# A change to a kernel

A Trainium2 kernel in raw Bass. Each change is traced through the code before it is run; then its result is given, and at the end why.

## The inputs

From the reference program:

~~~python
D_MODEL = 1024
BATCH = 1
SEQ = 256
DEPTH = 1
DEC_BATCH = 8
DEC_SEQ = 16
PAST_LEN = 128
CHUNK = 64
HEAD_DIM = 64
H_A = 8
H_B = 8
D_A = H_A * 2 * HEAD_DIM
D_B = H_B * HEAD_DIM
BAND_CHUNKS = 8
REL_CLIP = 128
Q_BLOCK = 128
SPLITS = [D_A, 2 * D_A, 3 * D_A, 3 * D_A + D_B, 3 * D_A + 2 * D_B, 3 * D_A + 3 * D_B,
          3 * D_A + 3 * D_B + D_MODEL]
N_IN = 3 * D_A + 3 * D_B + 2 * D_MODEL
N_EXPERTS = 64
TOP_K = 8
N_GROUP = 8
TOPK_GROUP = 4
D_EXPERT = 256
ROUTED_SCALE = 2.5
EXPERT_BLOCK = 256
ALPHA = (2 * DEPTH) ** 0.25
BETA = (8 * DEPTH) ** -0.25
LN_EPS = 1e-5
NEG = -1e30
kernel_name = "streaming_diffattn_chunkband_moe_step"
~~~

The reference program's inputs, by name, type and shape:

~~~text
x_prompt: float32 [1, 256, 1024]
x_sample: float32 [8, 16, 1024]
cache_k_diff: float32 [1, 8, 128, 8, 2, 64]
cache_v_diff: float32 [1, 8, 128, 8, 128]
cache_k_band: float32 [1, 8, 128, 8, 64]
cache_v_band: float32 [1, 8, 128, 8, 64]
c_prompt: float32 [1, 1024]
c_sample: float32 [8, 1024]
w_ada: float32 [1, 1024, 6144]
b_ada: float32 [1, 6144]
w_in: float32 [1, 1024, 6656]
b_in: float32 [1, 6656]
lambda_q1: float32 [1, 64]
lambda_k1: float32 [1, 64]
lambda_q2: float32 [1, 64]
lambda_k2: float32 [1, 64]
subln_g: float32 [1, 128]
rel_bias: float32 [1, 8, 257]
p_a: float32 [1, 1024, 1024]
p_b: float32 [1, 512, 1024]
w_out: float32 [1, 1024, 1024]
ln1_g: float32 [1, 1024]
ln1_b: float32 [1, 1024]
w_router: float32 [1, 1024, 64]
e_bias: float32 [1, 64]
w1: float32 [1, 64, 1024, 256]
w3: float32 [1, 64, 1024, 256]
w2: float32 [1, 64, 256, 1024]
ws1: float32 [1, 1024, 256]
ws3: float32 [1, 1024, 256]
ws2: float32 [1, 256, 1024]
ln2_g: float32 [1, 1024]
ln2_b: float32 [1, 1024]
~~~

## The kernel

This version passes the check below. Parts that the changes do not touch are left out, as marked.

~~~python
from contextlib import ExitStack
import concourse.bass as bass
import concourse.mybir as mybir
import numpy as np
ALU = mybir.AluOpType
ACT = mybir.ActivationFunctionType
AX = mybir.AxisListType
F32 = mybir.dt.float32
F16 = mybir.dt.float16
I32 = mybir.dt.int32
U32 = mybir.dt.uint32
P = 128
D = 1024
KD = D // P
SEQ, NSEQ, NF, PAST = 256, 8, 16, 128
NC = 1 + NSEQ
NT = 3
# ... lines 18 to 24 left out
N_IN = 3 * DA + 3 * DB + 2 * D
CW = 512
E, TOPK, NG, TOPG, F = 64, 8, 8, 4, 256
SLOTS = 64
XB = (TOK * TOPK - 1) // SLOTS
NBLK = E + XB
# ... lines 31 to 40 left out
def layer_norm(dve, link, ln, out, x):
    stats, mv, rstd = ln.stats, ln.mv, ln.rstd
    for i in range(2):
        link(dve.bn_stats(stats[:, 6 * i:6 * i + 6], x[:, CW * i:CW * i + CW]))
    link(dve.bn_aggr(mv[:, :], stats[:, :]))
    dve.tensor_scalar(mv[:, 1:2], mv[:, 1:2], EPS, None, ALU.add).then_inc(ln.var_done, 1)
    ln.count += 1
    dve.wait_ge(ln.rstd_done, ln.count)
    link(dve.tensor_scalar(out, x, mv[:, 0:1], rstd[:, 0:1], ALU.subtract, ALU.mult))
def layer_norm_state(t, sb, sem, tag):
    ln = Shared()
    ln.stats, ln.mv, ln.rstd = sb("stats" + tag, [P, 12]), sb("mv" + tag, [P, 2]), sb("rstd" + tag, [P, 1])
    ln.power, ln.count = t.power, 0
    ln.var_done, ln.rstd_done = sem("var_done" + tag), sem("rstd_done" + tag)
    return ln
def rsqrts(pool, ln, *norms):
    for n in norms:
        pool.wait_ge(ln.var_done, n + 1)
        pool.tensor_tensor(ln.rstd[:, :], ln.mv[:, 1:2], ln.power[:, 0:1], ALU.pow).then_inc(ln.rstd_done, 1)
def make_link(eng, sem):
    count = [0]
    def link(ins):
        count[0] += 1
        ins.then_inc(sem, 1)
        eng.wait_ge(sem, count[0])
    return link
def conditioning(nc, t):
    PS = t.PS
    with ExitStack() as ctx:
        sb = lambda n, s, d=F32: ctx.enter_context(nc.sbuf_tensor(n, s, d))
        sem = t.phase_semaphore
        NA = 2 * D // CW
        c_rows = sb("c_rows", [NC, D])
# ... lines 74 to 76 left out
        shift = sb("shift", [P, 2, D])
        scale = sb("scale", [P, 2, D])
        u = sb("u", [P, NT, D])
        ln = layer_norm_state(t, sb, sem, "_1")
# ... lines 81 to 86 left out
        block = ctx.enter_context(nc.Block())
        @block.sync
        def _(sp):
            sp.dma_start(c_rows[0:1, :], t.c_prompt).then_inc(c_in, 16)
            sp.dma_start(c_rows[1:NC, :], t.c_sample).then_inc(c_in, 16)
            for j in range(4):
                src = t.b_ada.rearrange("l (c j n) -> l j c n", j=4, n=P)[:, j, 0:NA]
                sp.dma_start(b_q[32 * j:32 * j + 32], src.to_broadcast([32, NA, P])).then_inc(bada_in, 16)
            for i in range(NA):
                if i >= 2:
                    sp.wait_ge(ada_mm, i - 1)
                sp.dma_start(t.W[:, i % 2], t.w_ada[0].rearrange("(k p) n -> p k n", p=P)[:, :, CW * i:CW * i + CW]).then_inc(ada_in[i % 2], 16)
                if i == 1:
                    for n in range(2):
                        sp.dma_start(t.X[:, n], t.x_prompt[0, P * n:P * n + P]).then_inc(x_in, 16)
                    sp.dma_start(t.X[:, 2], t.x_sample.rearrange("b s d -> (b s) d")).then_inc(x_in, 16)
            sp.wait_ge(ada_ev, NA)
            for j in range(4):
                dst = t.mod.rearrange("r (c j n) -> r j c n", j=4, n=P)[:, j, 0:NA]
                sp.dma_start(dst, mod_q[32 * j:32 * j + NC]).then_inc(mod_out, 16)
            sp.wait_ge(mod_out, 64)
            t.load_mod(sp, shift, 0, mod_back)
            t.load_mod(sp, scale, 1, mod_back)
            for c in range(2):
                sp.dma_start(t.W[:, c], t.w_in[0].rearrange("(k p) n -> p k n", p=P)[:, :, CW * c:CW * c + CW]).then_inc(t.win_in[c], 16)
        @block.scalar
        def _(act):
            act.wait_ge(c_in, 32)
            act.activation(c_rows[:, :], c_rows[:, :], ACT.Silu).then_inc(silu_done, 1)
            for n in range(6):
                act.wait_ge(ut_mm, n + 1)
                tile, half = n // 2, n % 2
                act.copy(t.uT[:, 4 * half:4 * half + 4, P * tile:P * tile + P],
                         PS[:, 2 + n % 2].rearrange("p (k q) -> p k q", k=4)).then_inc(ut_ev, 1)
        @block.vector
        def _(dve):
            link = make_link(dve, dve_step)
            dve.memset(cT[:, :, :], 0.0).then_inc(ct_zero, 1)
            dve.wait_ge(ct_zero, 1)
            dve.wait_ge(ct_mm, 1)
            dve.tensor_copy(cT[:, :, 0:NC], PS[:, 0, 0:KD * NC].rearrange("p (k r) -> p k r", k=KD)).then_inc(ct_done, 1)
            dve.wait_ge(x_in, 48)
            for n in range(NT):
                layer_norm(dve, link, ln, u[:, n], t.X[:, n])
            dve.wait_ge(bada_in, 64)
            for i in range(NA):
                dve.wait_ge(ada_mm, i + 1)
                dve.tensor_tensor(mod_q[:, i], PS[:, i % 2, 0:P], b_q[:, i], ALU.add).then_inc(ada_ev, 1)
            dve.wait_ge(mod_back, 64)
            for n in range(NT):
                g = n // 2
                link(dve.scalar_tensor_tensor(u[:, n], scale[:, g], 1.0, u[:, n], ALU.add, ALU.mult))
                dve.tensor_tensor(u[:, n], u[:, n], shift[:, g], ALU.add).then_inc(u_done, 1)
        @block.gpsimd
        def _(pool):
            t.build_identity(pool)
            rsqrts(pool, ln, *range(NT))
        @block.tensor
        def _(pe):
            pe.wait_ge(t.ident_done, 2)
            pe.wait_ge(silu_done, 1)
            for k in range(KD):
                mm = pe.transpose(PS[:, 0, NC * k:NC * k + NC], c_rows[:, P * k:P * k + P], t.ident[0:NC, 0:NC])
            mm.then_inc(ct_mm, 1)
            pe.wait_ge(ct_done, 1)
            for i in range(NA):
                pe.wait_ge(ada_in[i % 2], 16 * (i // 2 + 1))
                if i >= 2:
                    pe.wait_ge(ada_ev, i - 1)
                for k in range(KD):
                    for j in range(4):
                        mm = pe.matmul(PS[32 * j:32 * j + 32, i % 2, 0:P], cT[:, k], t.W[:, i % 2, k, P * j:P * j + P],
                                       start=k == 0, stop=k == KD - 1)
                mm.then_inc(ada_mm, 1)
            for n in range(6):
                tile, half = n // 2, n % 2
                pe.wait_ge(u_done, tile + 1)
                if n >= 2:
                    pe.wait_ge(ut_ev, n - 1)
                for k in range(4):
                    mm = pe.transpose(PS[:, 2 + n % 2, P * k:P * k + P], u[:, tile, P * (4 * half + k):P * (4 * half + k) + P], t.ident[:, :])
                mm.then_inc(ut_mm, 1)
def projection_in(nc, t):
    PS = t.PS
    with ExitStack() as ctx:
        sb = lambda n, s, d=F32: ctx.enter_context(nc.sbuf_tensor(n, s, d))
        sem = t.phase_semaphore
        keys = sb("keys", [P, NT, DA + DB])
        b_col = sb("b_col", [P, NU])
        b_row = sb("b_row", [P, 2, CW])
        gate = sb("gate", [P, 2, CW])
        win_in = t.win_in
        wada = (t.oaT[:, :, :].rearrange("p k q -> p (k q)").rearrange("p (k n) -> p k n", n=CW),
                t.obT[:, :, :].rearrange("p k q -> p (k q)")[:, 0:2 * CW].rearrange("p (k n) -> p k n", n=CW))
        b_q = sb("b_q2", [P, 2, P])
        mod_q = sb("mod_q2", [P, 2, P])
        A0, NA = 2 * D // CW, 4 * D // CW
# ... lines 184 to 191 left out
        NCH = N_IN // CW
# ... lines 193 to 197 left out
        block = ctx.enter_context(nc.Block())
        @block.sync
        def _(sp):
            with nc.allow_non_contiguous_dma(reason="128 x 12 bias values, one column each"):
                for u0, c0, n in ((0, 0, 8), (8, 3 * DA, 4)):
                    sp.dma_start(b_col[:, u0:u0 + n], t.b_in[0, c0:c0 + P * n].rearrange("(u p) -> p u", p=P)).then_inc(bin_in, 16)
            for c in range(NCH):
                if c >= 2:
                    sp.wait_ge(z_mm, 1 + max(n for n, j in enumerate(jobs) if j[0] == c - 2))
                    sp.dma_start(t.W[:, c % 2], t.w_in[0].rearrange("(k p) n -> p k n", p=P)[:, :, CW * c:CW * c + CW]).then_inc(win_in[c % 2], 16)
                if c not in QC:
                    b = RC.index(c)
                    if b >= 2:
                        sp.wait_ge(z_ev_dve, NT * (b - 1))
                    sp.dma_start(b_row[:, b % 2], t.b_in[:, CW * c:CW * c + CW].to_broadcast([P, CW])).then_inc(brow_in[b % 2], 16)
                if c < NA:
                    if c:
                        sp.wait_ge(ada_mm, c)
                    src = t.w_ada[0].rearrange("(k p) n -> p k n", p=P)[:, :, CW * (A0 + c):CW * (A0 + c) + CW]
                    sp.dma_start(wada[0], src[:, 0:6]).then_inc(ada_in, 16)
                    sp.dma_start(wada[1], src[:, 6:8]).then_inc(ada_in, 16)
                    for j in range(4):
                        sp.dma_start(b_q[32 * j:32 * j + 32, c % 2], t.b_ada[:, CW * (A0 + c) + P * j:CW * (A0 + c) + P * j + P].to_broadcast([32, P])).then_inc(ada_in, 16)
                if c == 0:
                    constants.sync(sp)
        @block.gpsimd
        def _(pool):
            constants.gpsimd(pool)
            pool.wait_ge(t.zeros_done, 1)
            for n in range(E * SLOTS, NBLK * SLOTS, P):
                r = min(P, NBLK * SLOTS - n)
                pool.dma_start(t.y_dram[n:n + r], t.zeros[0:r, :]).then_inc(rows_zero, 16)
# ... lines 230 to 232 left out
            for c in range(NCH):
# ... lines 234 to 240 left out
                if c < NA:
                    pool.wait_ge(ada_ev, c + 1)
                    for j in range(4):
                        n0 = CW * (A0 + c) + P * j
# ... lines 245 to 250 left out
        def _(pe):
            def transpose_keys(c):
                for i in range(NT):
# ... lines 254 to 257 left out
                    for m in range(4):
                        mm = pe.transpose(PS[:, 6 + n % 2, P * m:P * m + P], keys[:, i, KC[c] + P * m:KC[c] + P * m + P], t.ident[:, :])
# ... lines 260 to 317 left out
        def _(dve):
# ... lines 319 to 325 left out
            for n, (c, i) in enumerate(jobs):
# ... lines 327 to 333 left out
                if c in GC:
# ... lines 335 to 339 left out
                    dve.sem_inc(z_ev_dve, 1)
                    continue
                dst = keys[:, i, KC[c]:KC[c] + CW] if c in KC else t.V[:, i, VC[c]:VC[c] + CW]
                dve.tensor_tensor(dst, PS[:, n % 5], b_row[:, b % 2], ALU.add).then_inc(z_ev_dve, 1)
def attention_constants(nc, t, sb, keys):
    sem = t.phase_semaphore
# ... lines 346 to 364 left out
    PS = t.PS
# ... lines 366 to 368 left out
    def sync(sp):
# ... lines 370 to 377 left out
        sp.dma_start(fall_p[:, :, :], bass.AP(h, 0, [[1, P], [NR, HB], [1, 256]])).then_inc(band_in, 16)
        sp.dma_start(fall_s[:, :], bass.AP(h, P - NF, [[NR, HB], [1, NF], [1, PAST + NF]])).then_inc(band_in, 16)
# ... lines 380 to 398 left out
    def vector(dve):
        link = make_link(dve, dve_step)
# ... lines 401 to 407 left out
        dve.tensor_copy(flip[:, :], t.ident[:, ::-1])
        dve.tensor_copy(flip16[:, :].rearrange("p (h q) -> p h q", q=NF),
                        t.ident[:, :].rearrange("p (h q) -> p h q", q=NF)[:, :, ::-1]).then_inc(flip_done, 1)
# ... lines 411 to 429 left out
        idv = t.ident[:, :].rearrange("p (i j q) -> p i j q", i=4, j=2)
# ... lines 431 to 434 left out
        for n in range(5):
            dve.wait_ge(flip_mm, n + 1)
            if n < 4:
                ins = dve.tensor_copy(t.band_p[:, 2 * n:2 * n + 2].rearrange("p h x -> p (h x)"), PS[:, 6 + n % 2])
            else:
                ins = dve.tensor_copy(t.sbias[:, 2], PS[:, 6, 0:PAST + NF])
            ins.then_inc(flip_ev, 1)
# ... lines 442 to 446 left out
def attention_prompt(nc, t):
    PS = t.PS
    GR = [(tile, g) for tile in range(2) for g in range(6)]
    with ExitStack() as ctx:
        sb = lambda n, s, d=F32: ctx.enter_context(nc.sbuf_tensor(n, s, d))
        sem = t.phase_semaphore
        L = sb("L", [P, 2, 2, 2, 256])
        mx = sb("mx", [P, 2, 4])
        lsum = sb("lsum", [P, 2, 4])
        A = sb("A", [P, 2, 4, 256])
# ... lines 457 to 466 left out
        block = ctx.enter_context(nc.Block())
# ... lines 468 to 470 left out
        def _(pool):
            for tile in range(2):
                pool.wait_ge(ms_done, tile + 1)
                pool.tensor_tensor(ss[:, :], ss[:, :], t.power[:, 0:HA], ALU.pow).then_inc(rms_done, 1)
        nmat = lambda tile, g: (2 if g < 4 else 4) * (tile + 1)
        @block.tensor
        def _(pe):
            def scores(n):
                tile, g = GR[n]
                S = P * (tile + 1)
                if n >= 2:
                    pe.wait_ge(lg_done, n - 1)
                for hh in range(2):
                    for j in range(2):
                        rows, u = heads(g, j, hh)
                        mm = pe.matmul(PS[:, 6 * (n % 2) + j, 256 * hh:256 * hh + S], t.qT[rows, u, P * tile:P * tile + P],
                                       t.kT[rows, u, 0:S], start=True, stop=True)
                mm.then_inc(sc_mm, 1)
            def turn(n):
# ... lines 490 to 493 left out
                for m in range(nmat(tile, g)):
                    hd, st = m // (tile + 1), m % (tile + 1)
                    mm = pe.transpose(PS[:, 2 + m // 4, P * (m % 4):P * (m % 4) + P], A[:, n % 2, hd, P * st:P * st + P], t.ident[:, :])
# ... lines 497 to 513 left out
            def turn_out(tile):
                pe.wait_ge(o_norm, tile + 1)
                for b in range(3):
# ... lines 517 to 519 left out
                    for m in range(4):
                        src = O[:, tile, P * (4 * b + m):P * (4 * b + m) + P] if b < 2 else OBt[:, tile, P * m:P * m + P]
                        mm = pe.transpose(PS[:, 5, P * m:P * m + P], src, t.ident[:, :])
# ... lines 523 to 535 left out
        def _(dve):
            link = make_link(dve, dve_step)
            def logits(n):
# ... lines 539 to 543 left out
                for j in range(2):
                    bias = t.alibi_p[:, 2 * g:2 * g + 2, x0:256] if g < 4 else \
                        t.band_p[:, :, x0:256].rearrange("p (u j) x -> p u j x", j=2)[:, 2 * (g - 4):2 * (g - 4) + 2, j]
                    ins = dve.scalar_tensor_tensor(L[:, n % 2, j, :, 0:S], PS[:, 6 * (n % 2) + j].rearrange("p (h x) -> p h x", h=2)[:, :, 0:S],
                                                   SM, bias, ALU.mult, ALU.add)
                    link(ins)
                link(dve.tensor_reduce(mx[:, n % 2], L[:, n % 2, :, :, 0:S], AX.X, ALU.max))
                dve.tensor_scalar(mx[:, n % 2], mx[:, n % 2], -1.0, None, ALU.mult).then_inc(lg_done, 1)
            def weights(n):
                tile, g = GR[n]
                S = P * (tile + 1)
# ... lines 555 to 558 left out
                if g < 4:
                    link(dve.tensor_scalar(lsum[:, n % 2, 2:4], lsum[:, n % 2, 2:4], t.neg_lam[:, 0:1], None, ALU.mult))
                    for hh in range(2):
                        link(dve.tensor_scalar(A[:, n % 2, hh, 0:S], L[:, n % 2, 0, hh, 0:S], lsum[:, n % 2, hh:hh + 1], None, ALU.mult))
                        ins = dve.scalar_tensor_tensor(A[:, n % 2, hh, 0:S], L[:, n % 2, 1, hh, 0:S], lsum[:, n % 2, 2 + hh:3 + hh],
                                                       A[:, n % 2, hh, 0:S], ALU.mult, ALU.add)
                        if hh == 0:
                            link(ins)
                else:
                    for m in range(4):
                        ins = dve.tensor_scalar(A[:, n % 2, m, 0:S], L[:, n % 2, m % 2, m // 2, 0:S],
                                                lsum[:, n % 2, 2 * (m % 2) + m // 2:2 * (m % 2) + m // 2 + 1], None, ALU.mult)
                ins.then_inc(a_done, 1)
# ... lines 572 to 590 left out
        def _(act):
# ... lines 592 to 598 left out
            for n in range(len(GR) + 2):
                if n < len(GR):
                    tile, g = GR[n]
                    S = P * (tile + 1)
                    act.wait_ge(lg_done, n + 1)
                    for j in range(2):
                        for hh in range(2):
                            r = L[:, n % 2, j, hh, 0:S]
                            ins = act.activation(r, r, ACT.Exp, bias=mx[:, n % 2, 2 * j + hh:2 * j + hh + 1],
                                                 accum_out=lsum[:, n % 2, 2 * j + hh:2 * j + hh + 1])
                    ins.then_inc(exp_done, 1)
# ... lines 610 to 625 left out
def attention_sample(nc, t):
    PS = t.PS
    SW = PAST + NF
    with ExitStack() as ctx:
        sb = lambda n, s, d=F32: ctx.enter_context(nc.sbuf_tensor(n, s, d))
        sem = t.phase_semaphore
# ... lines 632 to 652 left out
        block = ctx.enter_context(nc.Block())
        @block.gpsimd
        def _(pool):
            pool.wait_ge(sms_done, 1)
            pool.tensor_tensor(sss[:, :], sss[:, :], t.power[0:64, :], ALU.pow).then_inc(srms_done, 1)
        @block.sync
        def _(sp):
            def load_keys(b):
                if b >= 2:
                    sp.wait_ge(kct_mm, 3 * b - 3)
                sp.dma_start(kc[:, b % 2, 0:8], t.ckd[b]).then_inc(kcache_in[b % 2], 16)
                sp.dma_start(kc[:, b % 2, 8:12], t.ckb[b]).then_inc(kcache_in[b % 2], 16)
            load_keys(0)
            load_keys(1)
            for b in range(NSEQ):
                if 1 <= b and b + 1 < NSEQ:
                    load_keys(b + 1)
                if b >= 2:
                    sp.wait_ge(spv_mm, b - 1)
                sp.dma_start(vc[:, b % 2, 0:8], t.cvd[b]).then_inc(vcache_in[b % 2], 16)
                sp.dma_start(vc[:, b % 2, 8:12], t.cvb[b]).then_inc(vcache_in[b % 2], 16)
        @block.tensor
        def _(pe):
            def turn_cache(b, groups=range(3)):
                pe.wait_ge(kcache_in[b % 2], 32 * (b // 2 + 1))
                for g in groups:
# ... lines 679 to 681 left out
                    for i in range(4):
                        mm = pe.transpose(PS[:, n % 2, P * i:P * i + P], kc[:, b % 2, 4 * g + i], t.ident[:, :])
                    mm.then_inc(kct_mm, 1)
            def scores(b):
# ... lines 686 to 689 left out
                for g in range(3):
                    for i in range(4):
                        u = 4 * g + i
                        rows = slice(32 * i, 32 * i + 32)
                        pe.matmul(PS[rows, 2 + 4 * (b % 2), SW * g:SW * g + PAST], qbd[:, b % 2, u], kcT[:, u], start=True, stop=True)
                        mm = pe.matmul(PS[rows, 2 + 4 * (b % 2), SW * g + PAST:SW * g + SW], qbd[:, b % 2, u],
                                       t.kT[:, u, 256 + NF * b:256 + NF * b + NF], start=True, stop=True)
                mm.then_inc(ssc_mm, 1)
            def turn_p(b):
# ... lines 699 to 701 left out
                for m in range(6):
                    src = Ls[:, b % 2, m // 2, 0:PAST] if m % 2 == 0 else Pn[:, b % 2, m // 2]
                    mm = pe.transpose(PS[:, 3 + m // 4, P * (m % 4):P * (m % 4) + P], src, t.ident[:, :])
# ... lines 705 to 730 left out
            for n in range(2):
                for i in range(4):
                    mm = pe.transpose(PS[:, n, P * i:P * i + P], Os[:, 2, 4 * n + i], t.ident[:, :])
# ... lines 734 to 742 left out
            for n in range(2):
                for i in range(NSEQ):
                    mm = pe.transpose(PS[:, n, 64 * i:64 * i + 64], On[:, NSEQ * n + i], t.ident[0:64, 0:64])
                mm.then_inc(sot_mm, 1)
        @block.scalar
        def _(act):
# ... lines 749 to 755 left out
            def exponents(b):
                act.wait_ge(slg_done, b + 1)
                for g in range(3):
                    r = Ls[:, b % 2, g]
                    ins = act.activation(r, r, ACT.Exp, bias=mxs[:, b % 2, g:g + 1], accum_out=sums[:, b % 2, g:g + 1])
                ins.then_inc(sexp_done, 1)
# ... lines 762 to 773 left out
            for n in range(2):
# ... lines 775 to 777 left out
                for b in range(4):
                    for j in range(2):
                        rows = slice(64 * j, 64 * j + 64)
                        ins = act.copy(ob[rows, b], src[rows, b, :, j])
                ins.then_inc(sot_ev, 1)
# ... lines 783 to 792 left out
        def _(dve):
# ... lines 794 to 796 left out
            def queries(b):
                if b >= 2:
                    dve.wait_ge(ssc_mm, b - 1)
                for j in range(2):
                    rows = slice(64 * j, 64 * j + 64)
                    ins = dve.tensor_copy(qbd[rows, b % 2, :, NF * j:NF * j + NF], t.qT[rows, :, 256 + NF * b:256 + NF * b + NF])
                ins.then_inc(q_done, 1)
# ... lines 804 to 835 left out
def projection_out(nc, t):
    PS = t.PS
    with ExitStack() as ctx:
        sb = lambda n, s, d=F32: ctx.enter_context(nc.sbuf_tensor(n, s, d))
        sem = t.phase_semaphore
        M = sb("M", [P, NT, D])
        MT = sb("MT", [P, KD, TOK])
        U2 = sb("U2", [P, NT, D])
        Wa = sb("Wa", [P, 2, KD, CW])
        Wb = sb("Wb", [P, 2, DB // P, CW])
        G = sb("gates_sb", [P, NT, 2, CW])
        gated = sb("gated", [P, 2, CW])
        gate1, shift2, scale2 = sb("gate1", [P, 2, D]), sb("shift2", [P, 2, D]), sb("scale2", [P, 2, D])
        ln1 = sb("ln1", [P, 2, D])
        ln = layer_norm_state(t, sb, sem, "_4")
# ... lines 851 to 853 left out
        vec_in = sem("vec_in")
# ... lines 855 to 857 left out
        block = ctx.enter_context(nc.Block())
        jobs = [(c, n) for c in range(2) for n in range(NT)]
        @block.sync
        def _(sp):
            def load_gates(m):
                c, n = jobs[m]
                for g in range(2):
                    sp.dma_start(G[:, m % NT, g], t.gates[2 * g + c, P * n:P * n + P]).then_inc(gt_in[m % NT], 16)
            for c in range(2):
                cols = slice(CW * c, CW * c + CW)
# ... lines 868 to 872 left out
            t.load_mod(sp, gate1, 2, vec_in)
            sp.dma_start(ln1[:, 0], t.ln1_g.to_broadcast([P, D])).then_inc(vec_in, 16)
            sp.dma_start(ln1[:, 1], t.ln1_b.to_broadcast([P, D])).then_inc(vec_in, 16)
            t.load_mod(sp, shift2, 3, vec_in)
            t.load_mod(sp, scale2, 4, vec_in)
# ... lines 878 to 880 left out
            for c in range(2):
                sp.wait_ge(p_mm, NT * (c + 1))
                sp.dma_start(Wa[:, c], t.w_out[0].rearrange("(k p) n -> p k n", p=P)[:, :, CW * c:CW * c + CW]).then_inc(wa_in[c], 16)
# ... lines 884 to 888 left out
        def _(pe):
# ... lines 890 to 901 left out
            def turn(n):
                pe.wait_ge(m_ev, NT + 1 + n)
                for half in range(2):
# ... lines 905 to 907 left out
                    for k in range(4):
                        mm = pe.transpose(PS[:, 4 + j % 2, P * k:P * k + P], M[:, n, P * (4 * half + k):P * (4 * half + k) + P], t.ident[:, :])
# ... lines 910 to 921 left out
            def turn_u2(n):
                pe.wait_ge(u2_done, n + 1)
                for half in range(2):
# ... lines 925 to 927 left out
                    for k in range(4):
                        mm = pe.transpose(PS[:, 4 + j % 2, P * k:P * k + P], U2[:, n, P * (4 * half + k):P * (4 * half + k) + P], t.ident[:, :])
# ... lines 930 to 941 left out
        def _(pool):
            rsqrts(pool, ln, *range(2 * NT))
        @block.scalar
        def _(act):
            for mm, ev, dst in ((mt_mm, mt_ev, MT), (u2t_mm, u2t_ev, t.hT)):
                for j in range(6):
                    act.wait_ge(mm, j + 1)
                    act.copy(dst[:, 4 * (j % 2):4 * (j % 2) + 4, P * (j // 2):P * (j // 2) + P],
                             PS[:, 4 + j % 2].rearrange("p (k q) -> p k q", k=4)).then_inc(ev, 1)
        @block.vector
        def _(dve):
            link = make_link(dve, dve_step)
            for m, (c, n) in enumerate(jobs):
                dve.wait_ge(p_mm, m + 1)
                dve.wait_ge(gt_in[m % NT], 32 * (m // NT + 1))
                link(dve.tensor_tensor(gated[:, :, :], PS[:, 2 * (m % 2):2 * (m % 2) + 2], G[:, m % NT], ALU.mult))
                link(dve.tensor_tensor(M[:, n, CW * c:CW * c + CW], gated[:, 0], gated[:, 1], ALU.add))
                dve.sem_inc(m_ev, 1)
            dve.wait_ge(vec_in, 96 + 32)
            for n in range(NT):
                dve.wait_ge(y_mm, n + 1)
                dve.wait_ge(mt_mm, 2 * n + 2)
                r = M[:, n]
                y = PS[:, 2 * (n % 2):2 * (n % 2) + 2].rearrange("p b x -> p (b x)")
                link(dve.tensor_tensor(r, y, gate1[:, n // 2], ALU.mult))
                dve.sem_inc(y_ev, 1)
                link(dve.scalar_tensor_tensor(r, t.X[:, n], ALPHA, r, ALU.mult, ALU.add))
                layer_norm(dve, link, ln, t.X[:, n], r)
                link(dve.tensor_tensor(t.X[:, n], t.X[:, n], ln1[:, 0], ALU.mult))
                link(dve.tensor_tensor(t.X[:, n], t.X[:, n], ln1[:, 1], ALU.add))
                layer_norm(dve, link, ln, r, t.X[:, n])
                link(dve.scalar_tensor_tensor(r, scale2[:, n // 2], 1.0, r, ALU.add, ALU.mult))
                dve.tensor_tensor(U2[:, n].rearrange("r (k p) -> r p k", k=KD), r.rearrange("r (p k) -> r p k", k=KD),
                                  shift2[:, n // 2].rearrange("r (p k) -> r p k", k=KD), ALU.add).then_inc(u2_done, 1)
def load_expert(sp, t, e, i):
    s = t.wexp_in[i]
    sp.dma_start(t.W13[:, i, 0], t.w1v[e] if isinstance(e, int) else t.w1v[bass.ds(e, 1)].rearrange("e p k n -> (e p) k n")).then_inc(s, 16)
    sp.dma_start(t.W13[:, i, 1], t.w3v[e] if isinstance(e, int) else t.w3v[bass.ds(e, 1)].rearrange("e p k n -> (e p) k n")).then_inc(s, 16)
    sp.dma_start(t.W2[:, i], t.w2v[e] if isinstance(e, int) else t.w2v[bass.ds(e, 1)].rearrange("e p k n -> (e p) k n")).then_inc(s, 16)
def routing(nc, t):
    PS = t.PS
    with ExitStack() as ctx:
        sb = lambda n, s, d=F32: ctx.enter_context(nc.sbuf_tensor(n, s, d))
        sem = t.phase_semaphore
        wr = sb("wr", [P, KD, E])
        ws13 = sb("ws13", [P, KD, 2, F])
        ws2 = sb("ws2_sb", [P, 2, D])
# ... lines 989 to 995 left out
        oh = sb("oh", [P, NT, TOPK, E])
        tmp = sb("tmp", [P, TOPK, E])
# ... lines 998 to 1006 left out
        ck, si, ci = sb("ck", [P, TOPK]), sb("si", [P, TOPK], I32), sb("ci", [P, TOPK], I32)
        sf, cf = sb("sf", [P, TOPK]), sb("cf", [P, TOPK])
        SL = sb("SL", [P, 2, TOPK, SLOTS], F16)
        CB = sb("CB", [P, 2, TOPK, NBLK], F16)
        CBf = sb("CBf", [P, TOPK, NBLK])
# ... lines 1012 to 1018 left out
        block = ctx.enter_context(nc.Block())
        @block.sync
        def _(sp):
            sp.dma_start(wr[:, :, :], t.w_router[0].rearrange("(p k) e -> p k e", k=KD)).then_inc(wr_in, 16)
            sp.dma_start(ebias[:, :], t.e_bias.to_broadcast([P, E])).then_inc(eb_in, 16)
            sp.dma_start(ws13[:, :, 0], t.ws1[0].rearrange("(p k) n -> p k n", k=KD)).then_inc(ws_in, 16)
            sp.dma_start(ws13[:, :, 1], t.ws3[0].rearrange("(p k) n -> p k n", k=KD)).then_inc(ws_in, 16)
            sp.dma_start(ws2[:, :, :], t.ws2[0].rearrange("(p k) n -> p k n", k=2)).then_inc(ws_in, 16)
            for i in range(WB):
                load_expert(sp, t, i, i)
        @block.gpsimd
        def _(pool):
            pool.iota(io_i[:, :], pattern=[[1, P]], base=0, channel_multiplier=0).then_inc(iota_done, 1)
            pool.iota(tk_i[:, :], pattern=[[P, NT]], base=0, channel_multiplier=1).then_inc(iota_done, 1)
            pool.iota(gi[:, :, :], pattern=[[1, NG], [-1, NG]], base=0, channel_multiplier=0).then_inc(iota_done, 1)
        @block.tensor
        def _(pe):
# ... lines 1036 to 1055 left out
            for n in range(NT):
# ... lines 1057 to 1059 left out
                for j in range(2):
                    mm = pe.transpose(PS[:, 6, P * j:P * j + P], sh_h[:, n, P * j:P * j + P], t.ident[:, :])
# ... lines 1062 to 1065 left out
                for c in range(2):
                    for j in range(2):
                        mm = pe.matmul(PS[:, 4 + 3 * c], sh_T[:, n % 2, j], ws2[:, j, CW * c:CW * c + CW], start=j == 0, stop=j == 1)
                mm.then_inc(sy_mm, 1)
            for n in range(NT):
                pe.wait_ge(code_done, n + 1)
                for k in range(TOPK):
                    mm = pe.matmul(PS[0:SLOTS, 5, 0:NBLK], SL[:, n % 2, k], CB[:, n % 2, k], start=n + k == 0, stop=n == NT - 1 and k == TOPK - 1)
                mm.then_inc(list_mm, 1)
        @block.scalar
        def _(act):
            for n in range(NT):
                act.wait_ge(r_mm, n + 1)
                act.activation(sc[:, n], PS[:, n, 0:E], ACT.Sigmoid).then_inc(sig_done, 1)
            for n in range(NT):
                act.wait_ge(s_mm, n + 1)
                if n >= 2:
                    act.wait_ge(s_hid, n - 1)
                act.activation(sh_g[:, n % 2], PS[:, 4 + n % 2, 0:F], ACT.Silu).then_inc(s_silu, 1)
            for n in range(NT):
                act.wait_ge(st_mm, n + 1)
                if n >= 2:
                    act.wait_ge(sy_mm, n - 1)
                act.copy(sh_T[:, n % 2].rearrange("p j q -> p (j q)"), PS[:, 6, 0:2 * P]).then_inc(st_ev, 1)
                act.wait_ge(sy_mm, n + 1)
                for c in range(2):
                    ins = act.copy(t.acc[:, n, CW * c:CW * c + CW], PS[:, 4 + 3 * c])
                ins.then_inc(sy_ev, 1)
        @block.vector
        def _(dve):
# ... lines 1096 to 1108 left out
            for n in range(NT):
                dve.wait_ge(sig_done, n + 1)
                link(dve.tensor_tensor(bi[:, :], sc[:, n], ebias[:, :], ALU.add))
                for g in range(NG):
                    ins = dve.max(g8[:, g], bi[:, 8 * g:8 * g + 8])
                link(ins)
# ... lines 1115 to 1131 left out
                link(dve.tensor_tensor(oh[:, n], io[:, 0:E].unsqueeze(1).to_broadcast([P, TOPK, E]),
                                       i8f[:, :].unsqueeze(2).to_broadcast([P, TOPK, E]), ALU.is_equal))
                with nc.allow_low_precision("a count of at most one"):
                    dve.tensor_reduce(mask[:, n], oh[:, n].rearrange("p k e -> p e k"), AX.X, ALU.add).then_inc(mask_done, 1)
                link(dve.tensor_tensor(tmp[:, :, :], oh[:, n], sc[:, n].unsqueeze(1).to_broadcast([P, TOPK, E]), ALU.mult))
                link(dve.tensor_reduce(t.wts[:, n], tmp[:, :, :], AX.X, ALU.add))
                link(dve.tensor_reduce(wsum[:, :], t.wts[:, n], AX.X, ALU.add))
                link(dve.reciprocal(wsum[:, :], wsum[:, :]))
                link(dve.tensor_scalar(t.wts[:, n], t.wts[:, n], wsum[:, 0:1], ROUTED_SCALE, ALU.mult, ALU.mult))
# ... lines 1141 to 1152 left out
            for n in range(NT):
# ... lines 1154 to 1158 left out
                link(dve.tensor_tensor(tmp[:, :, :], oh[:, n], code[:, :].unsqueeze(1).to_broadcast([P, TOPK, E]), ALU.mult))
                link(dve.tensor_reduce(ck[:, :], tmp[:, :, :], AX.X, ALU.add))
                link(dve.tensor_copy(t.rows[:, n], ck[:, :]))
                link(dve.tensor_scalar(si[:, :], t.rows[:, n], SLOTS - 1, None, ALU.bitwise_and))
                link(dve.tensor_scalar(ci[:, :], t.rows[:, n], 6, None, ALU.logical_shift_right))
# ... lines 1164 to 1167 left out
                link(dve.tensor_tensor(SL[:, n % 2], io[:, 0:SLOTS].unsqueeze(1).to_broadcast([P, TOPK, SLOTS]),
                                       sf[:, :].unsqueeze(2).to_broadcast([P, TOPK, SLOTS]), ALU.is_equal))
                link(dve.tensor_tensor(CBf[:, :, :], io[:, 0:NBLK].unsqueeze(1).to_broadcast([P, TOPK, NBLK]),
                                       cf[:, :].unsqueeze(2).to_broadcast([P, TOPK, NBLK]), ALU.is_equal))
# ... lines 1172 to 1175 left out
def experts(nc, t):
    PS = t.PS
    with ExitStack() as ctx:
        sb = lambda n, s, d=F32: ctx.enter_context(nc.sbuf_tensor(n, s, d))
        sem = t.phase_semaphore
        XG = sb("XG", [SLOTS, WB, D])
        XT = sb("XT", [P, 2, KD, SLOTS])
        sg, hid, hidT = sb("sg", [SLOTS, 2, F]), sb("hid", [SLOTS, 2, F]), sb("hidT", [P, 2, 2, SLOTS])
        Y = sb("Y", [P, 2, CW])
        ix = sb("ix", [SLOTS, WB], I32)
        XGo, XTo = sb("XGo", [SLOTS, D]), sb("XTo", [P, KD, SLOTS])
        sgo, hido, hidTo = sb("sgo", [SLOTS, F]), sb("hido", [SLOTS, F]), sb("hidTo", [P, 2, SLOTS])
        Yo = sb("Yo", [P, CW])
# ... lines 1189 to 1196 left out
        block = ctx.enter_context(nc.Block())
        def at(it, i, off=0):
            return it * WB + (i + off)
        def extra(eng, e, step):
            lo = eng.value_load(t.ov[0:1, bass.ds(e, 1)], min_val=0, max_val=XB)
            hi = eng.value_load(t.ov[0:1, bass.ds(e + 1, 1)], min_val=0, max_val=XB)
# ... lines 1203 to 1208 left out
        def stand_alone(eng):
            eng.sem_inc(waited, 1)
# ... lines 1211 to 1219 left out
        def _(sp):
            def store_extra(g):
                sp.wait_ge(o_ye, g + 2)
                for h in range(2):
                    sp.dma_start(t.y_dram[bass.ds((g + E) * SLOTS, SLOTS), CW * h:CW * h + CW], Yo[64 * h:64 * h + 64, :]).then_inc(o_out, 16)
            def body(it, i, last):
                sp.wait_ge(yy_ev, at(it, i, 1))
                for h in range(2):
                    sp.dma_start(t.y_dram[bass.ds(at(it, i) * SLOTS, SLOTS), CW * h:CW * h + CW], Y[64 * h:64 * h + 64, i % 2]).then_inc(y_out[i % 2], 16)
                extra(sp, at(it, i), store_extra)
                if not last:
                    load_expert(sp, t, at(it, i, WB), i)
            sp.sem_inc(o_out, 32)
            loops(sp, body)
            for i in range(2):
                sp.wait_ge(y_out[i], 32 * E // 2)
            total = sp.value_load(t.ov[0:1, E:E + 1], min_val=0, max_val=XB)
            sp.wait_ge(o_out, total * 32 + 32)
            stand_alone(sp)
        @block.gpsimd
        def _(pool):
            def gather(e, i, n):
                pool.tensor_copy(ix[:, i:i + 1], t.tokens[:, bass.ds(e, 1)]).then_inc(ix_done, 1)
                pool.wait_ge(ix_done, n)
                stand_alone(pool)
                pool.indirect_dma_start(XG[:, i], None, t.h_dram, bass.IndirectOffsetOnAxis(ap=ix[:, i:i + 1], axis=0)).then_inc(g_in[i], 16)
            def gather_next(g):
                pool.wait_ge(o_xt, g + 1)
                pool.tensor_copy(ixo[:, 0:1], t.tokens[:, bass.ds(g + E + 1, 1)]).then_inc(o_ix, 1)
                pool.wait_ge(o_ix, g + 2)
                stand_alone(pool)
                pool.indirect_dma_start(XGo[:, :], None, t.h_dram, bass.IndirectOffsetOnAxis(ap=ixo[:, 0:1], axis=0)).then_inc(o_in, 16)
            for i in range(WB):
                gather(i, i, i + 1)
            pool.tensor_copy(ixo[:, 0:1], t.tokens[:, E:E + 1]).then_inc(o_ix, 1)
            pool.wait_ge(o_ix, 1)
            pool.indirect_dma_start(XGo[:, :], None, t.h_dram, bass.IndirectOffsetOnAxis(ap=ixo[:, 0:1], axis=0)).then_inc(o_in, 16)
            def body(it, i, last):
                extra(pool, at(it, i), gather_next)
                if not last:
                    pool.wait_ge(xt_mm, at(it, i, 1))
                    gather(at(it, i, WB), i, at(it, i, WB + 1))
            loops(pool, body)
        @block.tensor
        def _(pe):
            def turn(n, i, it):
# ... lines 1266 to 1268 left out
                for k in range(KD):
                    mm = pe.transpose(PS[:, 0, SLOTS * k:SLOTS * k + SLOTS], XG[:, i, P * k:P * k + P], t.ident[0:SLOTS, 0:SLOTS])
# ... lines 1271 to 1279 left out
            def turn_extra():
                for k in range(KD):
                    mm = pe.transpose(PS[:, 1, SLOTS * k:SLOTS * k + SLOTS], XGo[:, P * k:P * k + P], t.ident[0:SLOTS, 0:SLOTS])
                mm.then_inc(o_xt, 1)
            def extra_block(i):
                def step(g):
# ... lines 1286 to 1296 left out
                    for j in range(2):
                        mm = pe.transpose(PS[:, 7, SLOTS * j:SLOTS * j + SLOTS], hido[:, P * j:P * j + P], t.ident[0:SLOTS, 0:SLOTS])
                    mm.then_inc(o_ht, 1)
                    pe.wait_ge(o_he, g + 1)
                    for j in range(2):
                        for h in range(2):
                            mm = pe.matmul(PS[64 * h:64 * h + 64, 7], hidTo[:, j], t.W2[:, i, j, CW * h:CW * h + CW], start=j == 0, stop=j == 1)
                    mm.then_inc(o_y, 1)
                return step
            def body(it, i, last):
# ... lines 1307 to 1314 left out
                for j in range(2):
                    mm = pe.transpose(PS[:, 4, SLOTS * j:SLOTS * j + SLOTS], hid[:, i % 2, P * j:P * j + P], t.ident[0:SLOTS, 0:SLOTS])
# ... lines 1317 to 1321 left out
                for j in range(2):
                    for h in range(2):
                        mm = pe.matmul(PS[64 * h:64 * h + 64, 5 + i % 2], hidT[:, i % 2, j], t.W2[:, i, j, CW * h:CW * h + CW], start=j == 0, stop=j == 1)
# ... lines 1325 to 1361 left out
        def _(dve):
            def hidden(n, i):
                dve.wait_ge(silu_done, n + 1)
                once_above(dve, ht_mm, n - 1)
                dve.tensor_tensor(hid[:, i % 2].rearrange("r (j p) -> r p j", j=2), sg[:, i % 2].rearrange("r (p j) -> r p j", j=2),
                                  PS[SLOTS:P, 2 + i % 2, 0:F].rearrange("r (p j) -> r p j", j=2), ALU.mult).then_inc(hid_done, 1)
            def step(g):
                dve.wait_ge(o_silu, g + 1)
                dve.tensor_tensor(hido[:, :].rearrange("r (j p) -> r p j", j=2), sgo[:, :].rearrange("r (p j) -> r p j", j=2),
                                  PS[SLOTS:P, 7, 0:F].rearrange("r (p j) -> r p j", j=2), ALU.mult).then_inc(o_hid, 1)
                dve.wait_ge(o_ht, g + 1)
                dve.tensor_copy(hidTo[:, :, :].rearrange("p j s -> p (j s)"), PS[:, 7, 0:P]).then_inc(o_he, 1)
                dve.wait_ge(o_out, g * 32 + 32)
                dve.wait_ge(o_y, g + 1)
                dve.tensor_copy(Yo[:, :], PS[:, 7]).then_inc(o_ye, 1)
            def body(it, i, last):
                n = at(it, i)
                dve.wait_ge(ht_mm, n + 1)
                once_above(dve, yy_mm, at(it, i, -1))
                dve.tensor_copy(hidT[:, i % 2].rearrange("p j s -> p (j s)"), PS[:, 4, 0:P]).then_inc(ht_ev, 1)
                if not last or i + 1 < WB:
                    hidden(at(it, i, 1), i + 1)
                dve.wait_ge(yy_mm, n + 1)
                once_above(dve, y_out[i % 2], (it * (WB // 2) + i // 2) * 32)
                dve.tensor_copy(Y[:, i % 2], PS[:, 5 + i % 2]).then_inc(yy_ev, 1)
                extra(dve, n, step)
            dve.sem_inc(o_ye, 1)
# ... lines 1389 to 1416 stand in the diff
            sp.dma_start(vec[:, 2], t.ln2_g.to_broadcast([P, D])).then_inc(vec_in, 16)
            sp.dma_start(vec[:, 3], t.ln2_b.to_broadcast([P, D])).then_inc(vec_in, 16)
            for n in range(NT):
                sp.wait_ge(y_done, n + 1)
# ... lines 1421 to 1443 stand in the diff
       "ws1", "ws3", "ws2", "ln2_g", "ln2_b"]
OUTS = [("y_prompt", (1, SEQ, D)), ("y_sample", (NSEQ, NF, D)),
        ("k_diff_prompt", (1, 1, SEQ, HA, 2, HD)), ("v_diff_prompt", (1, 1, SEQ, HA, 2 * HD)),
        ("k_band_prompt", (1, 1, SEQ, HB, HD)), ("v_band_prompt", (1, 1, SEQ, HB, HD)),
        ("k_diff_sample", (1, NSEQ, NF, HA, 2, HD)), ("v_diff_sample", (1, NSEQ, NF, HA, 2 * HD)),
        ("k_band_sample", (1, NSEQ, NF, HB, HD)), ("v_band_sample", (1, NSEQ, NF, HB, HD))]
class Shared:
    pass
def streaming_layer(nc, a, o, stop=9, dump=None):
    t = Shared()
    t.x_prompt, t.x_sample, t.c_prompt, t.c_sample = a["x_prompt"], a["x_sample"], a["c_prompt"], a["c_sample"]
    t.w_ada, t.b_ada, t.w_in, t.b_in = a["w_ada"], a["b_ada"], a["w_in"], a["b_in"]
    t.subln_g, t.rel_bias, t.p_a, t.p_b = a["subln_g"], a["rel_bias"], a["p_a"], a["p_b"]
    t.w_out, t.ln1_g, t.ln1_b, t.w_router = a["w_out"], a["ln1_g"], a["ln1_b"], a["w_router"]
    t.e_bias, t.ws1, t.ws3, t.ws2 = a["e_bias"], a["ws1"], a["ws3"], a["ws2"]
    t.ln2_g, t.ln2_b = a["ln2_g"], a["ln2_b"]
    t.lq1, t.lk1, t.lq2, t.lk2 = (a[n] for n in ("lambda_q1", "lambda_k1", "lambda_q2", "lambda_k2"))
    t.ckd = a["cache_k_diff"].rearrange("l b s h j d -> (l b) s h (j d)")
    t.cvd = a["cache_v_diff"].rearrange("l b s h d -> (l b) s h d")
    t.ckb = a["cache_k_band"].rearrange("l b s (u j) d -> (l b) s u (j d)", j=2)
    t.cvb = a["cache_v_band"].rearrange("l b s (u j) d -> (l b) s u (j d)", j=2)
    t.w1v = a["w1"].rearrange("l e (p k) n -> (l e) p k n", k=KD)
    t.w3v = a["w3"].rearrange("l e (p k) n -> (l e) p k n", k=KD)
    t.w2v = a["w2"].rearrange("l e (p k) n -> (l e) p k n", k=2)
    t.yp = o["y_prompt"].rearrange("b s d -> (b s) d")
# ... lines 1469 to 1477 left out
    t.mod = nc.dram_tensor("mod", (1 + NSEQ, 6 * D), F32, kind="Internal").ap()
    t.rev_dram = nc.dram_tensor("rev_table", (HB, 3 * CLIP), F32, kind="Internal").ap()
    t.gates = nc.dram_tensor("gates", (len(GC), TOK, CW), F32, kind="Internal").ap()
    t.h_dram = nc.dram_tensor("h_rows", (TOK, D), F32, kind="Internal").ap()
    t.y_dram = nc.dram_tensor("expert_rows", (NBLK * SLOTS, D), F32, kind="Internal").ap()
    with ExitStack() as ctx:
        t.PS = ctx.enter_context(nc.psum_tensor("PS", [P, 8, CW], F32))
        used = []
        def scoped(scope, name, shape, dtype=F32):
            used.append(name)
            return scope.enter_context(nc.sbuf_tensor(f"{name}_{len(used)}", shape, dtype))
        t.zeros = scoped(ctx, "zeros", [P, D])
        t.power = scoped(ctx, "power", [P, 2 * NSEQ])
        t.ident = scoped(ctx, "ident", [P, P])
        t.X = scoped(ctx, "X", [P, NT, D])
# ... lines 1493 to 1506 left out
        def build_identity(pool):
            pool.memset(t.power[:, :], -0.5)
            pool.memset(t.zeros[:, :], 0.0).then_inc(t.zeros_done, 1)
            pool.memset(t.ident[:, :], 0.0).then_inc(t.ident_done, 1)
            pool.wait_ge(t.ident_done, 1)
            pool.affine_select(out=t.ident[:, :], in_=t.ident[:, :], compare_op=ALU.not_equal, fill=1.0, base=0,
                               pattern=[[-1, P]], channel_multiplier=1).then_inc(t.ident_done, 1)
        t.build_identity = build_identity
        def load_mod(sp, dst, part, s):
            cols = slice(D * part, D * part + D)
            sp.dma_start(dst[:, 0], t.mod[0:1, cols].to_broadcast([P, D])).then_inc(s, 16)
            sp.dma_start(dst[:, 1], bass.AP(t.mod.tensor, 6 * D + D * part, [[6 * D, NSEQ], [0, NF], [1, D]])).then_inc(s, 16)
        t.load_mod = load_mod
        with ExitStack() as mixer:
            t.oaT = scoped(mixer, "oaT", [P, HA, TOK])
            t.obT = scoped(mixer, "obT", [P, 4, TOK])
            with ExitStack() as attention:
# ... lines 1524 to 1532 left out
                with ExitStack() as scope:
                    t.W = scoped(scope, "W", [P, 2, KD, CW])
# ... lines 1535 to 1546 left out
        if stop > 3:
            t.acc = scoped(ctx, "acc", [P, NT, D])
            t.wts = scoped(ctx, "wts", [P, NT, TOPK])
            t.rows = scoped(ctx, "rows", [P, NT, TOPK], I32)
            t.tokens = scoped(ctx, "tokens", [SLOTS, NBLK + 1], I32)
            t.ov = scoped(ctx, "ov", [1, E + 1], I32)
            with ExitStack() as scope:
                t.W13 = scoped(scope, "W13", [P, WB, 2, KD, F])
                t.W2 = scoped(scope, "W2", [P, WB, 2, D])
# ... lines 1556 to 1572 left out
~~~

## The check

Each version is built for the chip and then run in the instruction-level simulator with its race detector on. The run must end, and the outputs must be finite and agree with the reference within bounds. A version can fail by a data race, a semaphore race, a deadlock, NaN or inf, wrong values, a read of memory that it has not written, or a refusal by the build. The simulator fills memory that was never written with NaN and refuses most reads of bytes that still belong to an earlier tile. The race detector takes semaphore waits and drains, with what follows from them, as order. Queue order serves between TensorE's matmuls and transposes, except in the row-tile case below; on another engine it does not order a compute instruction's write after an earlier compute instruction's read, whatever the distance. It also counts as data races, when nothing orders them, two engines on one PSUM bank and 32-partition quadrant, reads included; two matmuls from different row tiles of one tiling mode into one bank and quadrant; and two Pool instructions in which different Q7 cores both read or both write the same 16 partitions, the cores being counted from each operand's start partition. A wait on an engine's compute instruction covers its earlier compute instructions. Most reads of SBUF or PSUM bytes last written under another tensor's name are refused, padding included.

## Change 1, to the kernel above

~~~diff
--- before.py
+++ after.py
@@ -1389,28 +1389,38 @@
             hidden(0, 0)
             loops(dve, body)
 def combine(nc, t):
-    NB = 8
+    PS = t.PS
+    HALF = TOPK // 2
     with ExitStack() as ctx:
         sb = lambda n, s, d=F32: ctx.enter_context(nc.sbuf_tensor(n, s, d))
         sem = t.phase_semaphore
-        G = sb("G", [P, NB, D])
+        G = sb("G", [P, TOPK, D])
+        diag = sb("diag", [P, NT, HALF, P])
         vec = sb("vec7", [P, 4, D])
         ln = layer_norm_state(t, sb, sem, "_7")
-        row_in = [sem(f"row_in{i}") for i in range(NB)]
-        vec_in, row_used, y_done, fin_out = sem("vec7_in"), sem("row_used"), sem("y_done"), sem("fin_out")
+        row_in = [sem(f"row_in{k}") for k in range(TOPK)]
+        vec_in, row_dve, row_pe, sum_ev = sem("vec7_in"), sem("row_dve"), sem("row_pe"), sem("sum_ev")
+        diag_done, normed, scaled, y_done, fin_out = sem("diag_done"), sem("normed"), sem("scaled"), sem("y_done"), sem("fin_out")
         dve_step = sem("comb_dve")
         block = ctx.enter_context(nc.Block())
         @block.gpsimd
         def _(pool):
-            for n in range(NT):
-                for k in range(TOPK):
-                    j = TOPK * n + k
-                    if j >= NB:
-                        pool.wait_ge(row_used, j - NB + 1)
-                    pool.indirect_dma_start(G[:, j % NB], None, t.y_dram, bass.IndirectOffsetOnAxis(ap=t.rows[:, n, k:k + 1], axis=0)).then_inc(row_in[j % NB], 16)
-                if n:
-                    rsqrts(pool, ln, n - 1)
-            rsqrts(pool, ln, NT - 1)
+            def scale(n):
+                a = t.acc[:, n]
+                pool.wait_ge(normed, n + 1)
+                pool.tensor_tensor(a, a, vec[:, 2], ALU.mult).then_inc(scaled, 1)
+                pool.wait_ge(scaled, n + 1)
+                pool.tensor_tensor(a, a, vec[:, 3], ALU.add).then_inc(y_done, 1)
+            for n in range(NT):
+                for i in range(HALF):
+                    for k, used in ((i, row_dve), (HALF + i, row_pe)):
+                        if n:
+                            pool.wait_ge(used, HALF * (n - 1) + i + 1)
+                        pool.indirect_dma_start(G[:, k], None, t.y_dram, bass.IndirectOffsetOnAxis(ap=t.rows[:, n, k:k + 1], axis=0)).then_inc(row_in[k], 16)
+            for n in range(NT):
+                rsqrts(pool, ln, n)
+                if n < NT - 1:
+                    scale(n)
         @block.sync
         def _(sp):
             t.load_mod(sp, vec, 5, vec_in)
@@ -1421,23 +1431,45 @@
                 dst = t.yp[P * n:P * n + P] if n < 2 else t.ys
                 sp.dma_start(dst, t.acc[:, n]).then_inc(fin_out, 16)
             sp.wait_ge(fin_out, 16 * NT)
+        @block.tensor
+        def _(pe):
+            pe.wait_ge(diag_done, 1)
+            for n in range(NT):
+                if n >= 2:
+                    pe.wait_ge(sum_ev, n - 1)
+                for i in range(HALF):
+                    pe.wait_ge(row_in[HALF + i], 16 * (n + 1))
+                    for c in range(2):
+                        mm = pe.matmul(PS[:, 2 * (n % 2) + c], diag[:, n, i], G[:, HALF + i, CW * c:CW * c + CW],
+                                       start=i == 0, stop=i == HALF - 1)
+                    mm.then_inc(row_pe, 1)
         @block.vector
         def _(dve):
             link = make_link(dve, dve_step)
             for n in range(NT):
+                for i in range(HALF):
+                    ins = dve.tensor_scalar(diag[:, n, i], t.ident[:, :], t.wts[:, n, HALF + i:HALF + i + 1], None, ALU.mult)
+            ins.then_inc(diag_done, 1)
+            for n in range(NT):
                 a = t.acc[:, n]
-                for k in range(TOPK):
-                    j = TOPK * n + k
-                    dve.wait_ge(row_in[j % NB], 16 * (j // NB + 1))
-                    link(dve.scalar_tensor_tensor(a, G[:, j % NB], t.wts[:, n, k:k + 1], a, ALU.mult, ALU.add))
-                    dve.sem_inc(row_used, 1)
+                for k in range(HALF):
+                    dve.wait_ge(row_in[k], 16 * (n + 1))
+                    link(dve.scalar_tensor_tensor(a, G[:, k], t.wts[:, n, k:k + 1], a, ALU.mult, ALU.add))
+                    dve.sem_inc(row_dve, 1)
+                dve.wait_ge(row_pe, HALF * (n + 1))
+                link(dve.tensor_tensor(a, a, PS[:, 2 * (n % 2):2 * (n % 2) + 2].rearrange("p b x -> p (b x)"), ALU.add))
+                dve.sem_inc(sum_ev, 1)
                 if n == 0:
                     dve.wait_ge(vec_in, 64)
                 link(dve.tensor_tensor(a, a, vec[:, n // 2], ALU.mult))
                 link(dve.scalar_tensor_tensor(a, t.X[:, n], ALPHA, a, ALU.mult, ALU.add))
                 layer_norm(dve, link, ln, a, a)
-                link(dve.tensor_tensor(a, a, vec[:, 2], ALU.mult))
-                dve.tensor_tensor(a, a, vec[:, 3], ALU.add).then_inc(y_done, 1)
+                if n < NT - 1:
+                    dve.sem_inc(normed, 1)
+                else:
+                    dve.wait_ge(y_done, NT - 1)
+                    link(dve.tensor_tensor(a, a, vec[:, 2], ALU.mult))
+                    dve.tensor_tensor(a, a, vec[:, 3], ALU.add).then_inc(y_done, 1)
 INS = ["x_prompt", "x_sample", "cache_k_diff", "cache_v_diff", "cache_k_band", "cache_v_band", "c_prompt",
        "c_sample", "w_ada", "b_ada", "w_in", "b_in", "lambda_q1", "lambda_k1", "lambda_q2", "lambda_k2",
        "subln_g", "rel_bias", "p_a", "p_b", "w_out", "ln1_g", "ln1_b", "w_router", "e_bias", "w1", "w3", "w2",
~~~

### Trace

1. The diff, hunk by hunk.
   - `combine` drops `NB = 8`, takes `PS = t.PS` and sets `HALF = TOPK // 2` = 4.
   - `G` becomes `[P, TOPK, D]`, the same 8 rows. `diag` `[P, 3, 4, 128]` F32 is new. `row_used` is replaced by `row_dve` and `row_pe`. `sum_ev`, `diag_done`, `normed` and `scaled` are new.
   - Pool: a helper `scale(n)`; one loop of all 24 gathers; then a separate loop of `rsqrts(pool, ln, n)` with `scale(n)` for n = 0, 1.
   - PE: new block; diagonal matmuls of rows 4..7 into PS banks 0-1 (n even) and 2-3 (n odd), incrementing `row_pe`.
   - DVE: builds `diag`, accumulates rows 0..3, adds the PSUM pair, runs the layer norm, then signals `normed` or finishes tile 2 itself.

2. Space and operand legality. `G` stays at 8 x 4096 = 32768 bytes per partition. `diag` adds 3 x 4 x 128 x 4 = 6144 bytes, at a point where the experts' and routing scopes have been left. The growth is small. The matmul has an SBUF F32 stationary operand [128, 128], an F32 moving operand [128, 512] and an output of 512 fp32, which is exactly one 2 KiB bank. Pool's `tensor_tensor` operands in `scale` are `t.acc` and `vec`, both SBUF, so the PSUM ban on GpSimd is not touched.

3. `diag` contents and order. `diag[:, n, i]` is `t.ident` times the per-partition weight `t.wts[:, n, HALF + i]`. The product `diag.T @ G` scales row p by its own weight. Twelve writes are issued, and only the last carries `diag_done`. A wait on an engine's compute instruction covers its earlier compute instructions, so `pe.wait_ge(diag_done, 1)` orders all twelve. `t.ident` and `t.wts` were written under the same names in earlier blocks.

4. PSUM banks: can PE and DVE meet on one bank and quadrant?
   - n = 0: PE writes banks 0-1 and raises `row_pe` to 4. DVE waits for `row_pe` >= 4, then reads banks 0-1.
   - n = 1: PE writes banks 2-3, so it may overlap DVE's read of banks 0-1.
   - n = 2: PE waits for `sum_ev` >= 1, which is issued after the linked PSUM add of n = 0.
   - Each accumulation group has its own bank, with `start` at i = 0 and `stop` at i = 3. No conflict arises.

5. Gathers, first trip (n = 0). There is no wait. Pool issues k = 0, 4, 1, 5, 2, 6, 3, 7, each into its own slot with its own `row_in[k]`. DVE waits for 16 on `row_in[0..3]` and PE waits for 16 on `row_in[4..7]`. One DMA per semaphore is in flight, because a refill waits for the reader of that slot.

6. Gathers, middle trip (n = 1). `pool.wait_ge(used, HALF * (n - 1) + i + 1)` gives 1, 2, 3, 4 on both `row_dve` and `row_pe`. DVE in n = 0 raises `row_dve` to 4 through its k loop before it reaches the layer norm. PE in n = 0 raises `row_pe` to 4 with no need of DVE beyond `diag_done`. These eight gathers are issued.

7. Gathers, last trip (n = 2). The values are 4 x 1 + i + 1 = 5, 6, 7, 8. The first is `pool.wait_ge(row_dve, 5)`. Who brings `row_dve` from 4 to 5? Only `dve.sem_inc(row_dve, 1)` in DVE's n = 1 trip, k = 0. The question is whether DVE can reach n = 1 while Pool stands there.

8. DVE's path out of n = 0.
   - After `row_pe` >= 4 it adds the PSUM pair, increments `sum_ev`, passes `vec_in` >= 64 (two loads from `load_mod` plus two ln2 loads, 4 x 16), multiplies, adds X, and calls `layer_norm`.
   - There `tensor_scalar(...).then_inc(ln.var_done, 1)` makes `var_done` 1, `ln.count` becomes 1, and `dve.wait_ge(ln.rstd_done, 1)` follows.
   - `rstd_done` is incremented only in `rsqrts` on Pool.

9. Pool's position. `rsqrts(pool, ln, 0)` stands in the second `for n in range(NT)` loop, after all three trips of the gather loop. The removed code had `if n: rsqrts(pool, ln, n - 1)` inside the gather loop, so the rstd of tile 0 was produced after the gathers of tile 1 and before those of tile 2. That placement has gone.
   - Pool waits for `row_dve` >= 5, and the value is 4.
   - DVE waits for `rstd_done` >= 1, and the value is 0.
   - Pool cannot pass to its second loop, and DVE cannot start n = 1.

10. Can PE break the cycle? PE may go on through n = 1 as its rows land, reaching `row_pe` 8, and then n = 2 passes `sum_ev` >= 1 and waits for `row_in[4]` >= 48. It never increments `row_dve` or `rstd_done`. SP waits for `y_done` >= 1, which needs `scale(0)`. The cycle has no outside exit.

11. The tail, briefly.
   - `scale` reads `a` after `normed`, which `dve.sem_inc(normed, 1)` raises after a linked completion. Its in-place multiply and add are separated by `pool.wait_ge(scaled, n + 1)`.
   - `vec[:, 2]` is covered through DVE's `vec_in` wait before `normed`.
   - `y_done` gets Pool's 1 and 2, and DVE's third increment only after `dve.wait_ge(y_done, NT - 1)`, so its waits have one meaning.
   - Pool's operands all start at partition 0, so each core keeps its own 16 partitions.
   - No fault was found there.

12. Weighing. Nothing before the stall looks like a race or a refusal: the gathers of n = 0 and 1, the diagonals, the matmuls of banks 0-3 and the first PSUM add are all ordered. The stall between Pool's wait for `row_dve` 5 and DVE's wait for `rstd_done` 1 depends on no timing and occurs on every schedule. The forecast is a deadlock in `combine`.

Verdict before the run: it deadlocks (chance of passing: 2 in 100).

### Result

The version deadlocked.

~~~text
DeadlockException: Deadlock detected!
simulate(): machine quiescent with 38 timeline(s) still parked — deadlock:
  Core 0: PL waits for DVE, DVE waits for PL.
  The program has branches, so an instruction said to be still to come may never run.
  Core 0: PL is stuck at I-8390 (RegisterMove, just before kernel.py:1419): row_dve (Sem187) is 4 and must be >= 5. DVE I-8540 (EventSemaphore, just before kerne
~~~

## Trying a fix

Step 9 found this: PL, at I-8390, has `row_dve` (Sem187) at 4 and needs 5, while DVE needs `rstd_done` 1; the message is cut at DVE I-8540. Each tile's `rsqrts` and `scale` must precede the next-but-one tile's gathers.

~~~diff
--- before.py
+++ after.py
@@ -1418,8 +1418,8 @@
                             pool.wait_ge(used, HALF * (n - 1) + i + 1)
                         pool.indirect_dma_start(G[:, k], None, t.y_dram, bass.IndirectOffsetOnAxis(ap=t.rows[:, n, k:k + 1], axis=0)).then_inc(row_in[k], 16)
-            for n in range(NT):
-                rsqrts(pool, ln, n)
-                if n < NT - 1:
-                    scale(n)
+                if n:
+                    rsqrts(pool, ln, n - 1)
+                    scale(n - 1)
+            rsqrts(pool, ln, NT - 1)
         @block.sync
         def _(sp):
~~~

Pool now serves `rstd_done` 1 and scales tile 0 before it asks for `row_dve` 5, which DVE can then reach in tile 1. `scale(1)` precedes the last `rsqrts`, so DVE's wait for `y_done` 2 is met. Counts and storage stay unchanged: three rstd increments, two from `scale`. The remaining risk is a race in the diagonal matmuls or the tail that the stall hid; the semaphore orders recounted there look complete. Chance of passing: 92 in 100.

The patched version passed the check.

The pass confirms that Pool and DVE now get past tile 0 and that no race hid behind the stall; a chip was not tried. The patch cures the fault and gives up only the unbroken gather loop. The cause's "`rsqrts` and `scale` must precede" is too strong: only `rsqrts` of tile 0 must come before tile 2's gathers. DVE's tile 1 needs nothing from `scale(0)`, so placing it there too is a choice.

## Why change 1 failed

The deciding rule comes from the code: each engine runs its program's waits in order, and here each increment stands behind the other engine's wait. Before the change, `rsqrts(pool, ln, n - 1)` stood inside the gather loop, ahead of the gathers that needed DVE's next tile. A chip would hang too (not run): the Trainium skill's page "Debugging Trainium Hangs" names unsatisfiable semaphore waits as a cause.

The trace in hindsight. Steps 7 to 9 decided it, and they hold. Step 10 rightly excluded PE as a way out: it can take `row_pe` to 8 but never increments `row_dve` or `rstd_done`. The patched version keeps the diagonal matmuls, the banks 0-3 and the Pool `scale` helper unchanged, so its pass settles for the check that the points closed in steps 2 to 4 and 11 hold; on the chip they were not run. The forecast rested on no left-out lines; step 2's remark that the experts' and routing scopes have been left depends on lines that are not printed, since the calls are among them.

To carry over. When gathers with slot-reuse waits are hoisted ahead of other work on the same engine, compute the largest value each wait needs and check that the consumer can reach it without anything this engine issues later.
